# A change to a kernel

A Trainium2 kernel in Tile. Each change is traced through the code before it is run; then its result is given, and at the end why.

## The inputs

From the reference program:

~~~python
D_MODEL = 2048
BATCH = 1
SEQ = 256
DEPTH = 1
MIX_WIDTH = D_MODEL
SB_HEADS = 8
SB_HEAD_DIM = 128
SB_WIDTH = SB_HEADS * SB_HEAD_DIM
SB_BLOCK = 128
SSD_HEADS = 16
SSD_HEAD_DIM = 64
SSD_WIDTH = SSD_HEADS * SSD_HEAD_DIM
SSD_GROUPS = 2
SSD_STATE = 128
SSD_CONV = 4
SSD_CHUNK = 128
SSD_CONV_DIM = SSD_WIDTH + 2 * SSD_GROUPS * SSD_STATE
IN_PROJ_DIM = 3 * SB_WIDTH + SSD_WIDTH + SSD_CONV_DIM + SSD_HEADS
PEER_HEADS = 8
PEER_N_KEYS = 128
PEER_N_EXPERTS = PEER_N_KEYS * PEER_N_KEYS
PEER_KEY_DIM = 256
PEER_HALF = PEER_KEY_DIM // 2
PEER_TOPK = 16
PEER_TOKEN_BLOCK = 128
RMS_EPS = 1e-6
kernel_name = "hymba_sb_ssd_peer_block"
_drawn_inputs = setup_inputs
def setup_inputs(seed: int = 0) -> dict:
    key = jax.random.key(seed)
    ks = jax.random.split(key, 20)
    f32 = jnp.float32
    nrm = lambda k, shape, sc: jax.random.normal(k, shape, f32) * sc
    gain = lambda k, shape: 1.0 + 0.02 * jax.random.normal(k, shape, f32)
    dt0 = jnp.exp(jax.random.uniform(ks[8], (DEPTH, SSD_HEADS), f32, float(np.log(1e-3)), float(np.log(1e-1))))
    return {
        "x": jax.random.normal(ks[0], (BATCH, SEQ, D_MODEL), f32),
        "attn_norm": gain(ks[1], (DEPTH, D_MODEL)),
        "w_in": nrm(ks[2], (DEPTH, D_MODEL, IN_PROJ_DIM), D_MODEL ** -0.5),
        "sb_q_norm": gain(ks[3], (DEPTH, SB_HEAD_DIM)),
        "sb_k_norm": gain(ks[4], (DEPTH, SB_HEAD_DIM)),
        "conv_w": nrm(ks[5], (DEPTH, SSD_CONV, 1, SSD_CONV_DIM), SSD_CONV ** -0.5),
        "conv_b": nrm(ks[6], (DEPTH, SSD_CONV_DIM), 0.02),
        "dt_bias": jnp.log(jnp.expm1(dt0)),
        "a_log": jnp.log(jax.random.uniform(ks[9], (DEPTH, SSD_HEADS), f32, 1.0, 16.0)),
        "d_skip": gain(ks[10], (DEPTH, SSD_HEADS)),
        "sb_out_norm": gain(ks[11], (DEPTH, SB_WIDTH)),
        "ssd_out_norm": gain(ks[12], (DEPTH, SSD_WIDTH)),
        "w_out": nrm(ks[13], (DEPTH, MIX_WIDTH, D_MODEL), MIX_WIDTH ** -0.5),
        "ffn_norm": gain(ks[14], (DEPTH, D_MODEL)),
        "peer_query": nrm(ks[15], (DEPTH, D_MODEL, PEER_HEADS * PEER_KEY_DIM), D_MODEL ** -0.5),
        "peer_sub_keys": nrm(ks[16], (DEPTH, PEER_HEADS, 2, PEER_N_KEYS, PEER_HALF), PEER_HALF ** -0.5),
        "peer_down": nrm(ks[17], (DEPTH, PEER_N_EXPERTS, D_MODEL), D_MODEL ** -0.5),
        "peer_up": nrm(ks[18], (DEPTH, PEER_N_EXPERTS, D_MODEL), (PEER_HEADS * PEER_TOPK) ** -0.5),
    }
def setup_inputs(seed=0):
    import zlib
    import numpy as np
    out = dict(_drawn_inputs(seed))
    spreads = {}
    factors = {'attn_norm': 2.771,
     'sb_q_norm': 8.0,
     'sb_k_norm': 8.0,
     'conv_b': 4.12,
     'd_skip': 176.818,
     'sb_out_norm': 17.598,
     'ssd_out_norm': 16.497,
     'ffn_norm': 31.361}
    for name, (base, spread) in spreads.items():
        noise = np.random.default_rng([zlib.crc32(name.encode()), seed]).standard_normal(out[name].shape)
        drawn = base * np.exp(spread * noise) if base else spread * noise
        out[name] = __import__('jax').numpy.asarray(drawn.astype(out[name].dtype))
    for name, factor in factors.items():
        out[name] = (out[name] * factor).astype(out[name].dtype)
    return out
~~~

## The kernel

This version passes the check below. Parts that the changes do not touch are left out, as marked.

~~~python
from contextlib import ExitStack
import concourse.bass as bass
import concourse.tile as tile
from concourse import mybir
from concourse._compat import with_exitstack
F32 = mybir.dt.float32
F32R = mybir.dt.float32r
BF = mybir.dt.bfloat16
HF = mybir.dt.float16
I32 = mybir.dt.int32
U32 = mybir.dt.uint32
AF = mybir.ActivationFunctionType
OP = mybir.AluOpType
AX = mybir.AxisListType
PSUM = bass.MemoryType.PSUM
P = 128
T = 256
D = 2048
ND = D // P
H = 8
SH = 16
NK = 128
TOPK = 16
EPS = 1e-6
CAP = 80.0
NEG = -3.0e38
RUNS = [(a, TOPK // (a + 1)) for a in range(8)]
NCAND = sum(n for _, n in RUNS) + 8
C_ATTN = 0
C_FFN = 16
C_QN = 32
C_KN = 33
C_CW = 34
C_CB = C_CW + 48
C_SBO = C_CB + 12
C_SSO = C_SBO + 8
C_DSK = C_SSO + 8
NCOLS = C_DSK + 8
K_ID = 0
K_ONE = 128
K_NEG1 = 256
K_NT = 384
K_TU = 512
K_M = 640
K_MN = 1024
K_EPS = 1408
K_1 = 1409
K_I50 = 1410
K_ST = K_I50 + NCAND
NST = 64
K_MK = K_ST + NST
K_CP = K_MK + 3
K_BT = K_CP + 9 * P
K_HV = K_BT + 9 * P
K_LO = K_HV + P
NCONST = K_LO + 2
NE = NK * NK
NDN = 16
NSC = NK - NDN
SPC = (15, 15, 10, 10, 6, 6, 6, 6, 22)
CAPS = (17, 17, 12, 12, 7, 7, 7, 7, 25)
LC = len(CAPS) - 1
BASE = [sum(CAPS[:k]) for k in range(LC + 1)]
SIDES = (((0, 1), (2, 3)), ((0, 3), (2, 1)), ((0, 2), (1, 3)))
PHASE = (0, 0, 0, 0, 1, 1, 2, 2)
NTS = sum(CAPS)
NDT = SPC[0] + SPC[1]
NTH = sum(SPC[2:LC])
NTD = NTS - sum(SPC)
GENERAL = True
LOOK = 2
AHEAD = 5
LOOKT = 3
BUFD = (4, 6, 7)
LOOK2 = 1
G2T = 4
GX = 3
CR = 2.0
CLAG = 2
IR = 1.0
ILAG = 2
YR = 2
YC = 2
YT = 16
GR = 1.0
KP = 0
GW = 3
GLAG = 1
ZLAG = 4
OLAG = 7
TF = 10
XZ = 12
HU = 3
GU = 5
DU = 7
DN = 30
NE0 = 8
NPG = 4
YF = 3
HNP = 16
YP = 3
FR = (0.2, 0.35)
FLAG = 6
DLAG = 5
DLOOK = 4
RES0 = 14
NA = 4
TD = -3
HY = 1
FILL = (0,) * 16
PLP = 3
NCX = 2
NCY = 2
EV = 1
EF = (3, 1)
LP = 5
SDG = 5
XW = (1, 5)
XS = (4, 12)
XP = 0
CL = (1, 5, 16)
XQ = 3
SHA = 0.0
SHB = 0.0
SHC = 0.0
NRAW = 3
NHI = 3
NLO = 2
FIRST = 5
DSC = 5
PACE = ("dve", "pool", "act", "sp")
DKQ = 3
@with_exitstack
def tile_block(ctx: ExitStack, tc: tile.TileContext, xT, w_f, w_v, w_dt, w_o, w_q, sk, dnt, down, up,
               cols, hcols, cst, sel, sel2_, out):
    nc = tc.nc
    cp = ctx.enter_context(tc.tile_pool(name="cp", bufs=1))
    st = ctx.enter_context(tc.tile_pool(name="st", bufs=2))
    wk = ctx.enter_context(tc.tile_pool(name="wk", bufs=2))
    ps = ctx.enter_context(tc.tile_pool(name="ps", bufs=3, space=PSUM))
    dr = ctx.enter_context(tc.tile_pool(name="dr", bufs=1, space=bass.MemoryType.DRAM))
    def rot(name, tag, n, dt=F32):
        return cp.tile([P, n], dt, tag=tag, bufs=1, name=name)
    big = [rot(f"big{k}", f"b{k}", 4096) for k in range(4)]
    colt = rot("colt", "colt", NCOLS + 35)
    ident = rot("ident", "ident", P)
    misc = rot("misc", "misc", 2 + NCAND)
    iota = cp.tile([P, NK, G2T], BF, name="iota")
    gi = cp.tile([P, 5, T], BF, tag="gi", bufs=1, name="gi")
# ... lines 150 to 153 left out
    h_dram = dr.tile([P, ND, T], F32, name="h_dram")
    g_dram = dr.tile([NE + P, T], F32, name="g_dram")
    zd_dram = dr.tile([NDN * P, T], F32, name="zd_dram")
    hn_dram = dr.tile([P, 2 * ND * T], F32, name="hn_dram")
# ... lines 158 to 164 left out
    def slot(i, off=0, n=4096):
        return big[i][:, off:off + n]
    def oslot(i, off=0, n=4096):
        return odd[:, i * 4096 + off:i * 4096 + off + n]
    def w3(ap, b):
        return ap.rearrange("p (a b) -> p a b", b=b)
# ... lines 171 to 173 left out
    def ps_mm(name, shape=(P, T)):
        return ps.tile(list(shape), F32, tag="mm", bufs=3, name=name)
    def ps_at(name, shape=(P, T)):
        return ps.tile(list(shape), F32, tag="at", bufs=2, name=name)
    def ps_ms(name, shape=(P, T)):
        return ps.tile(list(shape), F32, tag="ms", bufs=3, name=name)
    def wtile(shape, name, dt=F32):
        return wk.tile(shape, dt, tag="w", bufs=6, name=name)
    def wide(name, shape=(P, 2 * T), dt=F32):
        return wk.tile(list(shape), dt, tag="v", bufs=2, name=name)
# ... lines 184 to 189 left out
    def raw_tile(name):
        return st.tile([P, 1024], F32, tag="raw", bufs=NRAW, name=f"raw_{name}")
    bufs = {"raw": NRAW, "hi": NHI, "lo": NLO}
    def split(raw, name, th="hi", tl="lo"):
        hi = st.tile([P, 1024], F32R, tag=th, bufs=bufs[th], name=f"hi_{name}")
        lo = st.tile([P, 1024], F32R, tag=tl, bufs=bufs[tl], name=f"lo_{name}")
        marks["act"] = nc.scalar.activation(hi, raw, AF.Copy).ins
        lo_count[0] += share[0]
        pool = lo_count[0] >= 1
        lo_count[0] -= pool
        eng = nc.gpsimd if pool else nc.vector
        marks["pool" if pool else "dve"] = eng.tensor_tensor(lo, raw, hi.bitcast(F32), op=OP.subtract).ins
        return hi, lo
    def load(src, name):
        raw = raw_tile(name)
        marks["sp"] = nc.sync.dma_start(raw, src).ins
        return split(raw, name)
    n_plain = [0]
    def load_plain(src, name, go):
        n = len(items)
        def get():
            tag = ("raw", "hi")[n_plain[0] % 2]
            n_plain[0] += 1
            raw = st.tile([P, 1024], F32, tag=tag, bufs=bufs[tag], name=f"raw_{name}")
            marks["sp"] = nc.sync.dma_start(raw, src).ins
            return raw
        fetches[n] = get
        items.append(((lambda: (fetched.pop(n),)), go))
    def mm_plain(acc, raw, mv, k):
        for j in range(8):
            marks["pe"] = nc.tensor.matmul(acc, raw[:, j * P:(j + 1) * P], mv[:, k * 8 + j, :], start=(k + j == 0), stop=(k * 8 + j == ND - 1)).ins
            if fine[0] and j in (1, 4, 6):
                work()
    def after(n, fn):
        due.append([n, fn])
    def tick():
        with ExitStack() as es:
            for k in PACE:
                if k in marks:
                    es.enter_context(tc.issue_after(marks[k]))
            work()
    def work():
        for g in list(bg):
            if next(g, "end") == "end":
                bg.remove(g)
        for e in list(due):
            e[0] -= 1
            if e[0] <= 0:
                due.remove(e)
                e[1]()
    def drain(g):
        for _ in g:
            pass
        if g in bg:
            bg.remove(g)
# ... lines 245 to 247 left out
    def stream(items, upto=None, only=None):
        n = len(items) if upto is None else upto
        i = stream.pos
        while i < n:
            for k in range(i, i + AHEAD):
                if k in fetches:
                    fetched[k] = fetches.pop(k)()
                elif k not in fetched and k not in loaded:
                    break
            for k in range(i, min(i + 1 + look[0], only or len(items))):
                if k not in loaded:
                    loaded[k] = items[k][0]()
            items[i][1](*loaded.pop(i))
            i += 1
            tick()
        stream.pos = i
# ... lines 264 to 266 left out
    def mm_half(acc, ah, al, hf, hi, lo, start, stop):
        for j in range(8):
            d = hf * 8 + j
            w = hi[:, j * P:(j + 1) * P]
            nc.tensor.matmul(acc, w, ah[:, d, :], start=(start and j == 0), stop=False)
            nc.tensor.matmul(acc, w, al[:, d, :], start=False, stop=False)
            if fine[0] and j % 4 == 3:
                work()
        for j in range(8):
            d = hf * 8 + j
            nc.tensor.matmul(acc, lo[:, j * P:(j + 1) * P], ah[:, d, :], start=False, stop=(stop and j == 7))
    def add_proj(src, get_h, name, done, order=(0, 1), get_acc=ps_mm, loader=None, keep=None):
        keep = {} if keep is None else keep
        for k in order:
            def go(hi, lo, k=k):
                if "acc" not in keep:
                    keep["acc"] = get_acc(name)
                    keep["n"] = 0
                ah, al = get_h()
                keep["n"] += 1
                mm_half(keep["acc"], ah, al, k, hi, lo, keep["n"] == 1, keep["n"] == 2)
                if keep["n"] == 2:
                    done(keep["acc"])
            if loader:
                items.append(((lambda k=k: loader(k)), go))
            else:
                items.append(((lambda k=k: load(src[:, k * 8:k * 8 + 8, :], f"{name}_{k}")), go))
        return keep
    def split_wide(dst_h, dst_l, src, eng):
        nc.scalar.activation(dst_h, src, AF.Copy)
        eng.tensor_tensor(dst_l, src, dst_h.bitcast(F32), op=OP.subtract)
    def split_gain(dst_h, dst_l, src, gain):
        nc.scalar.activation(dst_h, src, AF.Copy, scale=gain)
        nc.vector.scalar_tensor_tensor(dst_l, src, gain, dst_h.bitcast(F32), op0=OP.mult, op1=OP.subtract)
    def inv_rms(r, acc, n):
        nc.scalar.activation(r, acc, AF.Sqrt, bias=eps_c[0:r.shape[0]], scale=1.0 / n)
        nc.vector.reciprocal(r, r)
# ... lines 304 to 344 left out
    R = slice(0, SH)
    R3 = slice(0, 96)
    def parts3(dst, src):
        nc.vector.tensor_copy(dst[0:SH, :], src)
        nc.vector.tensor_tensor(t3f[R, :], src, dst[0:SH, :], op=OP.subtract)
        nc.vector.tensor_copy(t3[R, :], t3f[R, :])
        nc.vector.tensor_copy(dst[32:32 + SH, :], t3[R, :])
        nc.vector.tensor_tensor(t3f[R, :], t3f[R, :], t3[R, :], op=OP.subtract)
        nc.vector.tensor_copy(dst[64:64 + SH, :], t3f[R, :])
    def load_x(i):
        nc.sync.dma_start(xt[:, 2 * i:2 * i + 2, :], xT[:, 2 * i:2 * i + 2, :])
# ... lines 356 to 371 left out
    def x_stats():
        acc = ps_ms("xss")
        for q in range(4):
            nc.tensor.matmul(acc, ones, sqw[0][:, q * T:(q + 1) * T], start=(q == 0), stop=(q == 3))
        inv_rms(xinv, acc, D)
        nc.gpsimd.iota(oslot(1, 0, NK * G2T).bitcast(I32).rearrange("p (a b) -> p a b", b=G2T),
                       pattern=[[1, NK], [0, G2T]], base=0, channel_multiplier=0)
        nc.gpsimd.tensor_copy(iota.rearrange("p a b -> p (a b)"), oslot(1, 0, NK * G2T).bitcast(I32))
    def get_x():
        return xh, xl
    def xbc_done(f, acc):
        if f == 0:
            after(XQ, lambda: (x_stats(), xbc_evac(0, acc)))
        elif f == 1:
            after(XQ - 1, lambda: xbc_evac(1, acc))
        else:
            if f == 2:
                share[0] = SHA
            xbc_evac(f, acc)
    def xbc_evac(f, acc):
        xp = wide(f"xp{f}", (P, T + 3))
        nc.gpsimd.memset(xp[:, 0:3], 0.0)
        nc.vector.tensor_tensor(xp[:, 3:T + 3], acc, xinv, op=OP.mult)
        cv = wtile([P, T], f"cv{f}")
        cw = C_CW + 4 * f
        nc.scalar.activation(cv, xp[:, 3:T + 3], AF.Identity, bias=colt[:, C_CB + f:C_CB + f + 1], scale=colt[:, cw + 3:cw + 4])
        for j in range(3):
            nc.vector.scalar_tensor_tensor(cv, xp[:, j:j + T], colt[:, cw + j:cw + j + 1], cv, op0=OP.mult, op1=OP.add)
        nc.scalar.activation(xbc[:, f, :], cv, AF.Silu)
    for f in range(12):
        add_proj(w_f[16 + f], get_x, f"xb{f}", lambda acc, f=f: xbc_done(f, acc))
    def dt_load(k):
        raw = raw_tile(f"dt{k}")
        nc.gpsimd.memset(raw, 0.0)
        nc.scalar.dma_start(w3(raw, P)[:, :, 0:SH], w_dt[:, k * 8:k * 8 + 8, :])
        return split(raw, f"dt{k}")
# ... lines 408 to 527 left out
    def dt_done(acc):
        gens["ssd"] = ssd(acc)
        share[0] = SHB
        bg.append(gens["ssd"])
    add_proj(None, get_x, "dt", dt_done, loader=dt_load)
    def kq_sums(f0):
        j = f0 // 4
        for g in range(4):
            nc.tensor.matmul(gens["kqss"][32 * g:32 * g + 32, :], strip[:, 31 - j:63 - j], z_sb[:, (f0 + g) % 8, :],
                             start=(j == 0), stop=(j == 3), tile_position=(0, 32 * g))
    def kq_done(f, acc):
        if f == 0:
            gens["kqss"] = ps_ms("kqss")
        nc.vector.tensor_tensor(kq[:, f, :], acc, xinv, op=OP.mult)
        nc.scalar.activation(z_sb[:, f % 8, :], kq[:, f, :], AF.Square)
        if f % 4 == 3:
            after(DKQ, lambda: kq_sums(f - 3))
        if f == 15:
            gens["att"] = attention()
            bg.append(gens["att"])
    for f in range(16):
        add_proj(w_f[f], get_x, f"kq{f}", lambda acc, f=f: kq_done(f, acc))
    def attention():
        nc.vector.tensor_scalar(gq, colt[:, C_QN:C_QN + 1], colt[:, C_KN:C_KN + 1], P ** -0.5, op0=OP.mult, op1=OP.mult)
        for _ in range(DKQ + 1):
            yield
        while gens["ssd"] in bg:
            yield
        inv_rms(r16, gens["kqss"], P)
# ... lines 557 to 578 left out
        W = [w3(a, 384) for a in aw]
        A = [w3(a, 384) for a in ab_]
        def qn(h):
            bc = ps_at(f"qb{h}")
            nc.tensor.matmul(bc, sel2[:, h * P:(h + 1) * P], r163, start=True, stop=True)
            nc.vector.scalar_tensor_tensor(kq[:, 8 + h, :], kq[:, 8 + h, :], gq, bc, op0=OP.mult, op1=OP.mult)
        def logits(h):
            lg = ps_at(f"lg{h}", (P, 384))
            nc.tensor.matmul(lg[:, 0:T], kq[:, h, 0:P], kq[:, 8 + h, :], start=True, stop=True)
            nc.tensor.matmul(lg[:, T:384], kq[:, h, P:T], kq[:, 8 + h, P:T], start=True, stop=True)
            w = W[h // 4][:, h % 4, :]
            nc.vector.scalar_tensor_tensor(w[:, 0:T], lg[:, 0:T], invk[:, h:h + 1], mn_c[:, 0:T], op0=OP.mult, op1=OP.add)
            nc.vector.scalar_tensor_tensor(w[:, T:384], lg[:, T:384], invk[:, 16 + h:17 + h], mn_c[:, 0:P], op0=OP.mult, op1=OP.add)
        def keep_logs(g):
            nc.scalar.activation(ab_[g], aw[g], AF.Abs)
            nc.scalar.activation(ab_[g], ab_[g], AF.Exp, scale=-1.0)
            nc.scalar.activation(ab_[g], ab_[g], AF.Ln, bias=one_c)
            nc.vector.scalar_tensor_tensor(ab_[g], aw[g], 0.0, ab_[g], op0=OP.max, op1=OP.add)
        def later(h):
            w = W[h // 4][:, h % 4, :]
            a = A[h // 4][:, h % 4, :]
            l2 = ps_at(f"lt{h}", (P, 384))
            nc.tensor.matmul(l2, nt_c, a, start=True, stop=False)
            nc.tensor.matmul(l2[:, P:T], neg1, a[:, T:384], start=False, stop=True)
            nc.vector.tensor_tensor(w, w, l2, op=OP.add)
        def weigh(h):
            w = W[h // 4][:, h % 4, :]
            oo = ps_ms(f"oo{h}")
            nc.tensor.matmul(oo, v_sb[:, 0, h * P:(h + 1) * P], w[:, 0:T], start=True, stop=False)
            nc.tensor.matmul(oo[:, P:T], v_sb[:, 1, h * P:(h + 1) * P], w[:, T:384], start=False, stop=True)
            nc.vector.tensor_copy(oT[:, h, :], oo)
# ... lines 610 to 629 left out
        for h in range(0, H, 2):
            while f"v{h // 4}" not in gens:
                yield
            weigh(h)
# ... lines 634 to 638 left out
    def v_item(cc, d2):
        def go(hi, lo):
            if d2 == 0:
                gens["va"] = [ps_mm(f"v{cc}{tt}", (P, 512)) for tt in range(2)]
            va = gens["va"]
            for tt in range(2):
                for part, mv in ((xh, hi), (xl, hi), (xh, lo)):
                    for j in range(2):
                        d = 2 * d2 + j
                        nc.tensor.matmul(va[tt], part[:, d, tt * P:(tt + 1) * P], mv[:, j * 512:(j + 1) * 512],
                                         start=(d2 == 0 and j == 0 and part is xh and mv is hi),
                                         stop=(d == ND - 1 and mv is lo))
            if d2 == 7:
                for tt in range(2):
                    nc.scalar.activation(v_sb[:, tt, cc * 512:(cc + 1) * 512], va[tt], AF.Copy, scale=xcol[:, tt:tt + 1])
                gens[f"v{cc}"] = True
        items.append((lambda: load(w_v[cc, :, 2 * d2:2 * d2 + 2, :], f"v{cc}{d2}"), go))
    for cc in range(2):
        for d2 in range(8):
            v_item(cc, d2)
    def z_done(f, acc):
        if f == 0:
            gens["mhl"] = None
        nc.vector.tensor_tensor(z_sb[:, f, :], acc, xinv, op=OP.mult)
        nc.scalar.activation(z_sb[:, f, :], z_sb[:, f, :], AF.Silu)
        nc.vector.tensor_tensor(yT[:, f, :], yT[:, f, :], z_sb[:, f, :], op=OP.mult)
        g = f // 4
        if f % 4 == 0:
            gens[f"s{g}"] = mix(yT, range(4 * g, 4 * g + 4), C_SSO, 8, f"s{g}")
        next(gens[f"s{g}"])
        if f % 4 == 3:
            bg.append(gens[f"s{g}"])
    def mhl():
        if gens.get("mhl") is None:
            gens["mhl"] = rot("mhl", "hn", 8192, F32R)
        return gens["mhl"]
# ... lines 675 to 705 left out
    for f in range(8):
        add_proj(w_f[28 + f], get_x, f"z{f}", lambda acc, f=f: z_done(f, acc))
    def get_mix():
        return w3(mhl()[:, 0:4096], T), w3(mhl()[:, 4096:8192], T)
    def hg():
        if "hg" not in gens:
            gens["hg"] = rot("hg", "lo", 8192)
        return w3(gens["hg"][:, 0:4096], T)
# ... lines 714 to 733 left out
    for d in range(FIRST):
        add_proj(w_o[d], get_mix, f"wo{d}", lambda acc, d=d: wo_done(d, acc), order=(1,), keep=firsts[d])
    for d in range(FIRST, ND):
        add_proj(w_o[d], get_mix, f"wo{d}", lambda acc, d=d: wo_done(d, acc))
    def rest(n):
        for _ in range(n):
            yield
# ... lines 741 to 780 left out
    def q_done(hc, acc):
# ... lines 782 to 786 left out
        def scores():
# ... lines 788 to 799 left out
            if hc % 4 == 3 or hc == 13:
# ... lines 801 to 804 left out
                if hc == 15:
                    bg.append(listing())
        after(DSC, scores)
    def get_hn():
        return w3(gens["hnl"][:, 0:4096], T), w3(gens["hnl"][:, 4096:8192], T)
    def dn_done(i, acc):
        ge = wtile([P, T], f"ge{i}")
        nc.scalar.activation(ge, acc, AF.Gelu)
        after(SDG, lambda: nc.sync.dma_start(zd_dram[i * P:(i + 1) * P, :], ge))
    def dense(i):
        keep = {}
        for k in range(2):
            def go(raw, k=k):
                if k == 0:
                    keep["acc"] = ps_mm(f"dn{i}")
                mm_plain(keep["acc"], raw, xt, k)
                if k:
                    dn_done(i, keep["acc"])
            load_plain(dnt[i][:, k * 8:k * 8 + 8, :], f"dn{i}_{k}", go)
    def query(hc):
        keep = {}
        for k in range(2):
            def go(raw, k=k):
                if k == 0:
                    keep["acc"] = ps_mm(f"pq{hc}")
                mm_plain(keep["acc"], raw, hg(), k)
                if k:
                    q_done(hc, keep["acc"])
            load_plain(w_q[hc][:, k * 8:k * 8 + 8, :], f"pq{hc}_{k}", go)
    n_fill = 0
    for hc in range(16):
# ... lines 836 to 841 left out
        def pairs(v):
            v = v.rearrange("p t (h c) k -> p t h c k", c=2)
            return v[:, :, hs, 0, :], v[:, :, hs, 1, :]
        def heads(v):
            return v.rearrange("p (t h) k -> p t h k", t=2)[:, :, hs, :]
# ... lines 847 to 856 left out
        def both(v):
            return v.rearrange("p (t h) k -> p t h k", t=2)[:, :, h, :]
# ... lines 859 to 891 left out
    def bfs(o, n):
        return s1[:, o:o + n * NK // 2].bitcast(BF).rearrange("p (a b) -> p a b", b=NK)
# ... lines 894 to 904 left out
    idx_t = cp.tile([P, 2 * NTS + NTD + 1], I32, name="idx")
# ... lines 906 to 909 left out
    TT, TS = nc.vector.tensor_tensor, nc.vector.tensor_scalar
    def list_consts():
        nc.gpsimd.tensor_copy(iota_c, iota50.unsqueeze(2).to_broadcast([P, NCAND, TOPK]))
        nc.gpsimd.dma_start(s1[:, 0:1152].bitcast(BF), cst[:, K_CP:K_HV])
        nc.gpsimd.dma_start(s1[:, 1152:1280].bitcast(BF), cst[:, K_M:K_M + 2 * P])
        nc.gpsimd.dma_start(s1[:, 1280:1344].bitcast(BF), cst[:, K_HV:K_LO])
        nc.gpsimd.dma_start(lop, cst[:, K_LO:K_LO + 2])
    def at(v, n=NK):
        return v.unsqueeze(1).to_broadcast([P, n, G2T])
    def counts(cnt):
# ... lines 920 to 923 left out
        while t0 < T or q:
            credit += CR
            while q and q[0][0] <= step - CLAG:
                _, t, B, O = q.pop(0)
                for k in range(G2T):
                    nc.tensor.matmul(cnt[:, t // 64, :], B[:, :, k], O[:, :, k], start=(t % 64 + k == 0), stop=(t % 64 + k == 63))
            while t0 < T and credit >= 1 and len(q) < 5:
                credit -= 1
                if (t0 // G2T) % 3 == 2:
                    w = wide(f"cBO{t0}", (P, 2, NK, G2T), BF)
                    B, O = w[:, 0], w[:, 1]
                else:
                    B, O = wtile([P, NK, G2T], f"cB{t0}", BF), wtile([P, NK, G2T], f"cO{t0}", BF)
# ... lines 937 to 1077 left out
    def inverse(ip):
# ... lines 1079 to 1082 left out
        while c0 < NK or q:
            credit += IR
            while q and q[0][0] <= step - ILAG:
                _, c, B, A, A2 = q.pop(0)
                for k in range(G2T):
                    nc.tensor.matmul(ip, B[:, :, k], A[:, 1, :, k], start=(c + k == 0), stop=False)
                    nc.tensor.matmul(ip, B[:, :, k], A2[:, :, k], start=False, stop=(c + k == NK - 1))
            while c0 < NK and credit >= 1 and len(q) < 2:
                credit -= 1
                cs = slice(c0, c0 + G2T)
                B = wtile([P, NK, G2T], f"iB{c0}", BF)
                A2 = wtile([P, NTS, G2T], f"iA{c0}", BF)
                A = wide(f"iA{c0}", (P, 2, NTS, G2T), BF)
# ... lines 1096 to 1104 left out
    def gates():
        def onehots(t0):
            ts_ = slice(t0, t0 + G2T)
            B = wtile([P, NK, G2T], f"B_{t0}", BF)
            O = wtile([P, NK, G2T], f"O_{t0}", BF)
            A = wide(f"A_{t0}", (P, 2, NK, G2T), HF)
            TT(B, iota, at(i2T[:, ts_]), op=OP.is_equal)
            TT(O, iota, at(i1T[:, ts_]), op=OP.is_equal)
            nc.gpsimd.tensor_tensor(B, B, at(pT[:, ts_]), op=OP.mult)
            TT(A, O.unsqueeze(1).to_broadcast([P, 2, NK, G2T]), gT[:, :, ts_].unsqueeze(2).to_broadcast([P, 2, NK, G2T]), op=OP.mult)
            return t0, B, A
        def products(t0, B, A):
# ... lines 1117 to 1123 left out
            if o == P - G2T:
                h = t0 // P
                def put(c):
                    cs = slice(16 * c, 16 * c + 16)
                    nc.sync.dma_start(g_dram[0:NE].rearrange("(i p) t -> p i t", p=P)[:, cs, h * P:(h + 1) * P],
                                        gbuf[c // 2][:, c % 2 * 16:c % 2 * 16 + 16, :])
                gens["put"] = [lambda c=c: put(c) for c in (4, 5, 6, 7, 0, 1, 2, 3)]
                gens["last"] = h
        credit = 0.0
        q = []
        t0 = 0
        while t0 < T or q:
            if gens.get("put"):
                gens["put"].pop(0)()
                yield from rest(GW if t0 < T else GX)
                continue
            credit += GR
            while q and (len(q) > GLAG or t0 == T):
                products(*q.pop(0))
            while t0 < T and credit >= 1:
                credit -= 1
                q.append(onehots(t0))
                t0 += G2T
            yield
        while gens.get("put"):
            gens["put"].pop(0)()
            yield from rest(GX)
    def gated(n):
        while not gens.get("last") or len(gens["put"]) > n:
            work()
    def prepare():
        z = wtile([P, T], "zrow")
        nc.gpsimd.memset(z, 0.0)
        nc.gpsimd.dma_start(g_dram[NE:NE + P, :], z)
        for k in range(HNP):
            yield from rest(YP)
            c = slice(8192 // HNP * k, 8192 // HNP * (k + 1))
            nc.sync.dma_start(hn_dram[:, c], gens["hnl"][:, c].bitcast(F32))
# ... lines 1162 to 1168 left out
    def mixed(*runs):
        return [j for _, j in sorted(((i + 0.5 + 0.01 * r) / len(run), j) for r, run in enumerate(runs) for i, j in enumerate(run))]
# ... lines 1171 to 1193 left out
    def regions():
        lo_t = rot("raws", "lo", 8192)
        ring.extend(lo_t[:, 2048 * k:2048 * (k + 1)] for k in range(4))
    def pump(most=99):
        while most and pos[0] < len(gathers):
            what, j = gathers[pos[0]]
            if not ring:
                return
            where[what, j] = ring.pop(0)
            pos[0] += 1
            most -= 1
# ... lines 1205 to 1209 left out
    def row(what, j):
        return where[what, j]
    def release(what, j):
        ring.append(where.pop((what, j)))
        pump()
    def zh(n, w=P):
        if n < 4:
            return part["xa"][:, 3584 + P * n:3584 + P * n + w]
        if n < XZ:
            return part["zr"][:, P * (n - 4):P * (n - 4) + w]
        n -= XZ
        if n == 0:
            gated(2)
        if n < 32:
            return held("zh", "b0")[:, P * n:P * n + w]
        return held("zh2", "b1")[:, P * (n - 32):P * (n - 32) + w]
    def held(name, tag, dt=F32):
        if name not in part:
            part[name] = rot(name, tag, 4096, dt)
        return part[name]
    def zc(r):
        if r < 16:
            return held("zc", "xb")[:, T * r:T * (r + 1)]
        return part["xa"][:, 2048 + T * (r - 16):2048 + T * (r - 15)]
    def zd(j):
        n = dn_of[j]
        o = max(NTH - XZ - 32, 0) * P + sum(T if kind[i] == LC else P for i, m in dn_of.items() if m < n)
        return held("zh2", "b1")[:, o:o + (T if kind[j] == LC else P)]
    def hbuf():
        return held("hb", "b1", F32R).rearrange("p (x d t) -> p x d t", x=2, d=ND)
    def keep_tokens(k, c):
        a, b = SIDES[PHASE[k]][k % 2]
        ds = slice(4 * c, 4 * c + 4)
        for p in range(2):
            dst_ = hbuf()[:, p, ds, :].rearrange("p d (q t) -> p d q t", q=2)
            src = get_hn()[p][:, ds, :].rearrange("p d (q t) -> p d q t", q=4)[:, :, a:b + 1:b - a, :]
            if KP:
                nc.gpsimd.tensor_copy(dst_, src)
            else:
                nc.scalar.activation(dst_, src, AF.Copy)
    def hnt(p):
        gated(6 - 2 * p)
        return held(f"hnt{p}", f"b{p + 2}", F32R)
    def dcol(k, n=1):
        if "dsc" not in gens:
            gens["dsc"] = cp.tile([P, 8 * NDT + 128], F32, tag="gi", bufs=1, name="dsc")
        return gens["dsc"][:, NDT * k:NDT * (k + n)]
    def fetch_gate(dst, j, w):
        nc.gpsimd.indirect_dma_start(out=dst, out_offset=None, in_=g_half if w == P else g_dram,
                                     in_offset=bass.IndirectOffsetOnAxis(ap=idx[:, 1, j:j + 1], axis=0))
    pgs = []
    forming = []
    def pg_slot():
        while not pgs:
            forming.pop(0)[1]()
        return pgs.pop(0)
    def halves(k, v):
        a, b = SIDES[PHASE[k]][k % 2]
        return v[:, 64 * a:64 * a + 64], v[:, 64 * b:64 * b + 64]
    tcount = [0]
    def turned(tp, name, mark=False):
        tcount[0] += 1
        tag = ("hi", "lo", "hi")[tcount[0] % 3]
        w = st.tile([P, 1024], F32R, tag=tag, bufs=bufs[tag], name=name)
        hi, lo = w[:, 0:512], w[:, 512:1024]
        a = nc.scalar.activation(hi, tp, AF.Copy).ins
        d = nc.vector.tensor_tensor(lo, tp, hi.bitcast(F32), op=OP.subtract).ins
        if mark and "hnt" in gens:
            marks["act"], marks["dve"] = a, d
        return hi, lo
    zbank = []
    def unit_t(k, r):
        keep = {}
        j = BASE[k] + r
        a, b = sorted(SIDES[PHASE[k]][k % 2])
        def tokens(p, d):
            if b - a > 1:
                return hbuf()[:, p, d, :]
            return get_hn()[p][:, d, 64 * a:64 * a + P]
        def pre(s):
            tp = ps_mm(f"tp{j}_{s}", (P, 512))
            for dd in range(2):
                d = 2 * s + dd
                for i in range(2):
                    nc.tensor.transpose(tp[:, (2 * dd + i) * P:(2 * dd + i + 1) * P], row("down", j + i)[:, d * P:(d + 1) * P], ident)
            if s == 7:
                for i in range(2):
                    release("down", j + i)
            return turned(tp, f"t{j}_{s}", True)
        def go(hi, lo, s):
            if s == 0:
                if len(zbank) < DU:
                    zbank.append(ps_ms(f"z{j}", (P, 512)))
                else:
                    zbank.append(zbank[-2])
                keep["z"] = zbank[-1]
            z = keep["z"][:, 0:T]
            for dd in range(2):
                d = 2 * s + dd
                wh, wl = hi[:, dd * T:(dd + 1) * T], lo[:, dd * T:(dd + 1) * T]
                nc.tensor.matmul(z, tokens(0, d), wh, start=(d == 0), stop=False)
                nc.tensor.matmul(z, tokens(0, d), wl, start=False, stop=False)
                nc.tensor.matmul(z, tokens(1, d), wh, start=False, stop=(d == ND - 1))
            if s % 2 and last_b.get((k, r)) is not None:
                gated(0)
                with tc.issue_after(marks["act"]):
                    keep_tokens(last_b[k, r], s // 2)
            if s == 7 and (k, r) == ts_[TD][1:]:
                formed.extend(sorted(dn_of, key=lambda j: PHASE[kind[j]] if kind[j] < LC else 1))
            if s == 7:
                zt = wtile([P, T], f"zt{j}")
                nc.scalar.activation(zt, z, AF.Gelu)
                def back():
                    zT = keep["z"][:, T:2 * T]
                    for i in range(2):
                        nc.tensor.transpose(zT[:, i * P:(i + 1) * P], zt[:, i * P:(i + 1) * P], ident)
                    dst_ = zh(th_of[j], T)
                    a_, b_ = SIDES[PHASE[k]][k % 2]
                    if a_ < b_:
                        nc.scalar.activation(dst_, zT, AF.Copy)
                    else:
                        v, s_ = [x.rearrange("p (i h t) -> p i h t", i=2, h=2) for x in (dst_, zT)]
                        for h in range(2):
                            nc.scalar.activation(v[:, :, h, :], s_[:, :, 1 - h, :], AF.Copy)
                    formed.append(j)
                    formed.append(j + 1)
                after(ZLAG, back)
        return [((lambda s=s: pre(s)), (lambda hi, lo, s=s: go(hi, lo, s))) for s in range(8)]
    formed = []
    def unit_c(r):
        keep = {}
        def pre(s):
            tp = ps_mm(f"tc{r}_{s}", (P, 512))
            for dd in range(4):
                d = 4 * s + dd
                nc.tensor.transpose(tp[:, dd * P:(dd + 1) * P], row("down", BASE[LC] + r)[:, d * P:(d + 1) * P], ident)
            if s == 3:
                release("down", BASE[LC] + r)
            return turned(tp, f"c{r}_{s}")
        def go(hi, lo, s):
            if s == 0 and r == 0:
                part["xa"] = rot("xa2", "xa", 4096)
                ring.append(part["xa"][:, 0:2048])
                pump()
            if s == 0:
                keep["z"] = ps_ms(f"zc{r}")
            z = keep["z"]
            ah, al = get_hn()
            for dd in range(4):
                d = 4 * s + dd
                wh, wl = hi[:, dd * P:(dd + 1) * P], lo[:, dd * P:(dd + 1) * P]
                nc.tensor.matmul(z, wh, ah[:, d, :], start=(d == 0), stop=False)
                nc.tensor.matmul(z, wh, al[:, d, :], start=False, stop=False)
                nc.tensor.matmul(z, wl, ah[:, d, :], start=False, stop=(d == ND - 1))
            if s == 3:
                nc.scalar.activation(zc(r), z, AF.Gelu)
                formed.append(BASE[LC] + r)
        return [((lambda s=s: pre(s)), (lambda hi, lo, s=s: go(hi, lo, s))) for s in range(4)]
    d_list = sorted(d_of, key=d_of.get)
    prepped = [0]
    def d_prep(n):
        j = d_list[n]
        if n % 4 == 0:
            gens["otv"] = wide(f"ot{n}", (P, 4, P), F32R)
        o = gens["otv"][:, n % 4, :]
        gens[f"ot{n}"] = o
        pg = pg_slot()
        dcol(0)
        fetch_gate(pg[:, 0:P], j, P)
        def find():
            TS(pg[:, P:T], pg[:, 0:P], 0.0, None, op0=OP.is_gt)
            nc.vector.tensor_reduce(dcol(0)[:, n:n + 1], pg[:, 0:P], axis=AX.X, op=OP.add)
            nc.vector.scalar_tensor_tensor(pg[:, 0:P], pg[:, P:T], 1.0, iota[:, :, 0], op0=OP.mult, op1=OP.mult, accum_out=dcol(7)[:, n:n + 1])
            after(OLAG, turn_)
        def turn_():
            if "otb" not in gens:
                gens["otb"] = ps_ms("otb", (P, 512))
            ot = gens["otb"][:, n % 4 * P:(n % 4 + 1) * P]
            nc.tensor.transpose(ot, pg[:, P:T], ident)
            nc.scalar.activation(o, ot, AF.Copy)
            pgs.append(pg)
        after(DLAG, find)
        prepped[0] = n + 1
    def xbank():
        if "xb" not in gens:
            gens["xb"] = [ps_at(f"xt{k}", (P, 512)) for k in range(2)]
        gens["xb"].append(gens["xb"].pop(0))
        return gens["xb"][-1]
    def begin():
        while due:
            work()
        gens["oa"] = [[mk(f"out{tt}{dc}", (P, 512)) for dc, mk in enumerate(mks)]
                      for tt, mks in enumerate(((ps_mm, ps_ms, ps_ms, ps_ms), (ps_mm, ps_mm, ps_at, ps_at)))]
        stage[0] = 1
        marks.pop("pool", None)
        kept = held("zh2", "b1")[:, 3072:4096]
        nc.scalar.activation(kept, part["zr"], AF.Copy)
        part["zr"] = kept
        gens["x3"] = st.tile([P, 1024], F32R, tag="raw", bufs=NRAW, name="x3")
        v = rot("rows_hn", "hn", 8192)
        ring.extend(v[:, 2048 * k:2048 * (k + 1)] for k in range(4))
        pump()
    def unit_d(k, r):
        j = BASE[k] + r
        n = d_of[j]
        def pre(c):
            xe = xbank()
            for p in range(2):
                nc.tensor.matmul(xe, gens[f"ot{n}"], hnt(p)[:, 2048 * k + 512 * c:2048 * k + 512 * (c + 1)],
                                 start=(p == 0), stop=(p == 1))
            return (xe,)
        def go(xe, c):
            rw = row("down", j)[:, c * 512:(c + 1) * 512]
            nc.vector.scalar_tensor_tensor(rw, rw, 1.0, xe, op0=OP.mult, op1=OP.mult, accum_out=dcol(3, 4)[:, 4 * n + c:4 * n + c + 1])
            if c == 0 and n + DLOOK < NDT:
                d_prep(n + DLOOK)
            if c == 3:
                release("down", j)
                if n == NDT - 1:
                    sums()
                if n % 4 == 3 or n == NDT - 1:
                    m = n // 4 * 4
                    ms = slice(m, n + 1)
                    dga, dz, dsv = [dcol(k) for k in range(3)]
                    nc.vector.tensor_reduce(dz[:, ms], dcol(3, 4)[:, 4 * m:4 * n + 4].rearrange("p (n c) -> p n c", c=4), axis=AX.X, op=OP.add)
                    nc.scalar.activation(dz[:, ms], dz[:, ms], AF.Gelu)
                    TT(dsv[:, ms], dz[:, ms], dga[:, ms], op=OP.mult)
        return [((lambda c=c: pre(c)), (lambda xe, c=c: go(xe, c))) for c in range(4)]
    def turn_hn():
        for p in range(2):
            for tt in range(2):
                for c in range(4):
                    tp = ps_at(f"hnt{p}{tt}{c}", (P, 512))
                    for i in range(4):
                        d = 4 * c + i
                        o = 4096 * p + d * T + tt * P
                        nc.tensor.transpose(tp[:, i * P:(i + 1) * P], gens["hnl"][:, o:o + P].bitcast(F32), ident)
                    o = 2048 * tt + 512 * c
                    nc.scalar.activation(hnt(p)[:, o:o + 512], tp, AF.Copy)
                    yield
    multiplied = set()
    stage = [0]
    def fetch_form(j):
# ... lines 1453 to 1461 left out
        def multiply():
            if not sparse[j]:
                z = zd(j)
                if k < 4:
                    TT(z, pg[:, 0:P], zr[:, k % 2 * P:k % 2 * P + P], op=OP.mult)
                elif k < LC:
                    for h, (g, v) in enumerate(zip(halves(k, pg), halves(k, zr))):
                        TT(z[:, 64 * h:64 * h + 64], g, v, op=OP.mult)
                else:
                    TT(z, pg, zr, op=OP.mult)
                pgs.append(zr)
            elif k < 4:
                TT(zh(th_of[j]), zh(th_of[j]), pg[:, 0:P], op=OP.mult)
            elif k < LC:
                z = zh(th_of[j])
                for h, g in enumerate(halves(k, pg)):
                    TT(z[:, 64 * h:64 * h + 64], z[:, 64 * h:64 * h + 64], g, op=OP.mult)
            else:
                z = zc(j - BASE[LC])
                TT(z, z, pg, op=OP.mult)
            pgs.append(pg)
            multiplied.add(j)
        return multiply
    def form():
        done_ = 0
        credit = 0.0
        step = 0
        while done_ < NTH + SPC[LC] + NTD or forming:
            step += 1
            while forming and forming[0][0] <= step - FLAG:
                forming.pop(0)[1]()
            if formed:
                credit = min(credit + FR[stage[0]], 2.0)
                j = min(formed, key=order.index)
                if credit >= 1 and len(pgs) >= (1 if sparse[j] else 2):
                    credit -= 1
                    formed.remove(j)
                    forming.append((step, fetch_form(j)))
                    done_ += 1
            yield
    for _, k, r in cs_:
        items.extend(unit_c(r))
        gathers.append(("down", BASE[k] + r))
    t_mark = len(items)
    u_mark = []
    dus = [unit_d(k, r) for _, k, r in ds_]
    left = list(range(DN))
    for i, (_, k, r) in enumerate(ts_):
        u_mark.append(len(items))
        u = unit_t(k, r)
        gathers += [("down", BASE[k] + r + x) for x in range(2)]
        more = 2 if (i - DU) * (DN - len(ts_) + DU) % (len(ts_) - DU) < DN - len(ts_) + DU else 1
        for x in range(more if i >= DU else 0):
            n = left.pop(0)
            gathers.append(("down", d_list[n]))
            u[8 * x:8 * x + 4] = [v for p in zip(u[8 * x:8 * x + 4], dus[n]) for v in p]
        items.extend(u)
    d_mark = len(items)
    runs = [list(range(BASE[k], BASE[k] + CAPS[k])) for k in range(LC + 1)]
    ncs = (CAPS[LC] - NCX - NCY, NCX, NCY)
    order = []
    phase = []
    for f in range(3):
        c = runs[LC][sum(ncs[:f]):sum(ncs[:f + 1])]
        own = [[j for j in runs[k] if j not in order] for k in range(LC) if PHASE[k] == f]
        if f < 2:
            order += [c[0], *mixed(*own, c[1:-1]), c[-1]]
        else:
            order += [c[0], *mixed(own[0], own[1][:-3], c[1:]), *own[1][-3:]]
        phase += [f] * (len(order) - len(phase))
    on = [(0, 1) if kind[j] == LC else (kind[j] % 2,) for j in order]
    pieces = [(n, hf) for n in range(NTS) for hf in range(2)]
    for f in range(3):
        b = len(phase) - phase[::-1].index(f)
        a = b - (2 if f < 2 else 3)
        pieces[2 * a:2 * b] = [(n, hf) for hf in range(2) for n in range(a, b)]
    ends = {}
    starts = {}
    for i, (n, hf) in enumerate(pieces):
        for tt in on[n]:
            ends[phase[n], tt, hf] = i
            starts.setdefault((phase[n], tt, hf), i)
    pw = {}
    spent = []
    halves_of = {}
    def plain(n):
        return order[n] in runs[2][:NE0]
    def split_p(n):
        if n >= NTS or n in pw:
            return
        j = order[n]
        k = kind[j]
        f = phase[n]
        if k < 2 and sparse[j]:
            ph = wtile([P, T], f"p{n}", F32R)[:, 0:P]
            TS(ph, iota[:, :, 0], dcol(7)[:, d_of[j]:d_of[j] + 1], None, op0=OP.is_equal)
            pw[n] = (ph, None)
            return
        while j not in multiplied:
            work()
        src = zd(j) if not sparse[j] else zh(th_of[j]) if k < LC else zc(j - BASE[LC])
        if plain(n):
# ... lines 1564 to 1585 left out
    def p_cuts(src, k, f):
        if f == 0:
            return [(slice(0, T), src)]
        cuts = []
        for o, (a, b) in enumerate(SIDES[f] if k == LC else SIDES[f][k % 2:k % 2 + 1]):
            o *= P
            if a < b:
                cuts.append((slice(o, o + P), w3(src, 64)[:, a:b + 1:b - a, :]))
            else:
                cuts += [(slice(o, o + 64), src[:, 64 * a:64 * a + 64]), (slice(o + 64, o + P), src[:, 64 * b:64 * b + 64])]
        return cuts
    def used_up(j):
        halves_of[j] = halves_of.get(j, 0) + 1
        if halves_of[j] == 2:
            spent.append(j)
    def up_load(i):
# ... lines 1602 to 1608 left out
        hi = st.tile([P, 1024], F32R, tag=th, bufs=bufs[th], name=f"hi_up{n}_{hf}")
        lo = st.tile([P, 1024], F32R, tag=tl, bufs=bufs[tl], name=f"lo_up{n}_{hf}") if tl else gens["x3"]
# ... lines 1611 to 1618 left out
    def sums():
        gens["ob"] = [rot(f"ob{k}", f"b{2 + k}", 4096) for k in range(2)]
        for k in range(4):
            nc.sync.dma_start(htv()[:, 4 * k:4 * k + 4, :], h_dram[:, 4 * k:4 * k + 4, :])
    def htv():
        return w3(gens["ob"][1], T)
    def residual(tt, c):
        for d in range(4 * c, 4 * c + 4):
            nc.tensor.matmul(gens["oa"][tt][c][:, (d % 4) * P:(d % 4 + 1) * P], htv()[:, d, tt * P:(tt + 1) * P], ident,
                             start=False, stop=False)
    def obuf(tt, dc, n=1, k=1):
        o = (tt * 4 + dc) * 512
        return gens["ob"][k][:, o:o + n * 512]
# ... lines 1632 to 1654 left out
    def up_go(i, hi, lo):
        n, hf = pieces[i]
        oa = gens["oa"]
        while spent:
            release("up", spent.pop(0))
        for m, _ in pieces[i + 1:i + 1 + LP]:
            split_p(m)
# ... lines 1662 to 1676 left out
        if f < 2:
            if i == max(ends[f, tt, hf] for tt in range(2)):
                after(EV, lambda: turn(f, hf))
        else:
            for tt in range(2):
                if i == ends[f, tt, hf]:
                    for c in range(2):
                        after(EF[tt], lambda tt=tt, dc=2 * hf + c: finish(tt, dc))
    def finish(tt, dc):
        o = obuf(tt, dc)
        nc.vector.tensor_tensor(o, gens["oa"][tt][dc], o, op=OP.add)
        store(tt, dc)
    ups = [((lambda i=i: up_load(i)), (lambda hi, lo, i=i: up_go(i, hi, lo))) for i in range(2 * NTS)]
    items.extend(ups)
    gathers.extend(("up", order[n]) for n in dict.fromkeys(n for n, _ in pieces))
    def store(tt, dc):
        for k, q in enumerate(SIDES[-1][tt]):
            (nc.scalar if k else nc.sync).dma_start(out[64 * q:64 * q + 64, dc * 512:(dc + 1) * 512], obuf(tt, dc)[64 * k:64 * k + 64])
    def rest_tile(i):
# ... lines 1696 to 1705 left out
        for c0 in range(0, NK, G2T):
            B = wide(f"rest_B{c0}", (P, NK, G2T), BF)
# ... lines 1708 to 1772 left out
    for d in range(ND):
        for k in range(2):
            if d == XS[k]:
                loaded[k] = split(first[k], f"first{k}")
        gain = colt[:, C_ATTN + d:C_ATTN + d + 1]
        if d >= ND - XP:
            xg = wtile([P, T], f"xg{d}")
            nc.gpsimd.tensor_scalar(xg, xt[:, d, :], gain, None, op0=OP.mult)
            nc.gpsimd.tensor_copy(xh[:, d, :], xg)
            nc.gpsimd.tensor_tensor(xl[:, d, :], xg, xh[:, d, :].bitcast(F32), op=OP.subtract)
        else:
            split_gain(xh[:, d, :], xl[:, d, :], xt[:, d, :], gain)
    def squares():
        for q in range(4):
            xq = xt_t[:, 1024 * q:1024 * (q + 1)]
            nc.scalar.activation(sqw[q], xq, AF.Square)
            if q:
                nc.vector.tensor_tensor(sqw[0], sqw[0], sqw[q], op=OP.add)
            if q > 1:
                yield
    bg.append(squares())
    for k, n in enumerate(CL):
        after(n, lambda k=k: load_consts(k))
    stream(items, wo_mark)
    drain(gens["att"])
    drain(gens["s0"])
    stream(items, wo_mid)
    drain(gens["s1"])
    stream(items, s1_mark)
    bg.append(prepare())
    stream(items, s1_end - LOOK)
    while "listed" not in gens:
        work()
    look[0] = LOOKT
    part["zr"] = raw_tile("zr")
    stream(items, u_mark[HU])
    pg_all = [t[:, T * k:T * (k + 1)] for t in [raw_tile(f"small{k}") for k in range(2)] for k in range(4)]
    gens["hnt"] = turn_hn()
    bg.append(gens["hnt"])
    stream(items, u_mark[GU])
    while gens["hnt"] in bg:
        work()
    pgs.extend(pg_all[:NPG])
    gens["form"] = form()
    bg.append(gens["form"])
    for n in range(DLOOK):
        after(1 + 6 * n, lambda n=n: d_prep(n))
    stream(items, d_mark, d_mark)
    pgs.extend(pg_all[NPG:])
    begin()
    look[0] = LOOK2
    stream(items)
    while due:
        work()
    if GENERAL:
        part["rest"] = [rot(f"rest_{t}", t, 4096, dt) for t, dt in (("b0", F32), ("b1", F32), ("xa", F32R), ("xb", F32R), ("b2", F32))]
        n_rest = nc.values_load(nr_i[0:1, 0:1], min_val=0, max_val=NK)
        with tc.For_i(0, n_rest, 1) as i:
            rest_tile(i)
def _layout(x, attn_norm, w_in, sb_q_norm, sb_k_norm, conv_w, conv_b, dt_bias, a_log, d_skip,
            sb_out_norm, ssd_out_norm, w_out, ffn_norm, peer_query, peer_sub_keys, peer_down, peer_up):
    import numpy as np
    a = {k: np.asarray(v) for k, v in locals().items() if k != "np"}
    def tiles(w):
        return w.reshape(ND, P, -1, P).transpose(2, 1, 0, 3)
    def col(v):
        return v.reshape(-1, P).T
    w = a["w_in"][0]
    z0, b0, t0 = 3072, 4096, 5632
    r = {}
    r["xT"] = a["x"][0].reshape(T, ND, P).transpose(2, 1, 0)
    r["w_f"] = np.concatenate([tiles(w[:, 1024:2048]), tiles(w[:, 0:1024]), tiles(w[:, b0:t0]), tiles(w[:, z0:b0])])
    r["w_v"] = w[:, 2048:3072].reshape(ND, P, 2, 512).transpose(2, 1, 0, 3)
    r["w_dt"] = w[:, t0:].reshape(ND, P, SH).transpose(1, 0, 2)
    r["w_o"] = tiles(a["w_out"][0])
    r["w_q"] = tiles(a["peer_query"][0])
    r["sk"] = a["peer_sub_keys"][0].reshape(16, NK, P).transpose(2, 0, 1)
    r["down"] = a["peer_down"][0].reshape(NK, NK, D)
    r["dnt"] = a["peer_down"][0].reshape(NK, NK, ND, P)[NSC:].transpose(0, 3, 2, 1)
    r["up"] = a["peer_up"][0].reshape(NK, NK, D)
    cw = a["conv_w"][0][:, 0, :].reshape(4, 12, P).transpose(2, 1, 0).reshape(P, 48)
    r["cols"] = np.concatenate([col(a["attn_norm"][0]), col(a["ffn_norm"][0]), col(a["sb_q_norm"][0]), col(a["sb_k_norm"][0]),
                                cw, col(a["conv_b"][0]), col(a["sb_out_norm"][0]), col(a["ssd_out_norm"][0]),
                                col(np.repeat(a["d_skip"][0], 64))], axis=1)
    r["hcols"] = np.stack([a["dt_bias"][0], a["a_log"][0]], axis=1)
    one = np.ones((P, P), np.float32)
    strict = np.triu(one, 1)
    c = np.zeros((P, NCONST), np.float32)
    c[:, K_ID:K_ID + P] = np.eye(P, dtype=np.float32)
    c[:, K_ONE:K_ONE + P] = 1.0
    c[:, K_NEG1:K_NEG1 + P] = -1.0
    c[:, K_NT:K_NT + P] = -np.tril(one)
    c[:, K_TU:K_TU + P] = np.triu(one)
# ... lines 1866 to 1890 left out
def kernel(**inputs):
    import concourse.bacc as bacc
    from concourse.bass_utils import run_bass_kernel_spmd
    arrays = _layout(**inputs)
    nc = bacc.Bacc("TRN2", target_bir_lowering=False, num_devices=1)
    args = {k: nc.dram_tensor(f"in_{k}", v.shape, F32, kind="ExternalInput").ap() for k, v in arrays.items()}
    o = nc.dram_tensor("out_0", (T, D), F32, kind="ExternalOutput").ap()
    with tile.TileContext(nc) as tc:
        tile_block(tc, out=o, **args)
    res = run_bass_kernel_spmd(nc, [{f"in_{k}": v for k, v in arrays.items()}], core_ids=[0])
    return res.results[0]["out_0"].reshape(1, T, D)
~~~

## The check

Each version is built for the chip and then run in the instruction-level simulator with its race detector on. The run must end, and the outputs must be finite and agree with the reference within bounds. A version can fail by a data race, a semaphore race, a deadlock, NaN or inf, wrong values, a read of memory that it has not written, or a refusal by the build. The simulator fills memory that was never written with NaN and refuses most reads of bytes that still belong to an earlier tile. Tile gives a tile its slot at its first write; tiles of one tag take their slots in the order in which the code first writes them, while other ready work may be reordered; a deadlock over slots is found when the kernel is built. The race detector takes semaphore waits and drains, with what follows from them, as order. Queue order serves between TensorE's matmuls and transposes, except in the row-tile case below; on another engine it does not order a compute instruction's write after an earlier compute instruction's read, whatever the distance. It also counts as data races, when nothing orders them, two engines on one PSUM bank and 32-partition quadrant, reads included; two matmuls from different row tiles of one tiling mode into one bank and quadrant; and two Pool instructions in which different Q7 cores both read or both write the same 16 partitions, the cores being counted from each operand's start partition. A wait on an engine's compute instruction covers its earlier compute instructions. Most reads of SBUF or PSUM bytes last written under another tensor's name are refused, padding included.

## Change 1, to the kernel above

~~~diff
--- before.py
+++ after.py
@@ -1396,6 +1396,7 @@
         gens["xb"].append(gens["xb"].pop(0))
         return gens["xb"][-1]
     def begin():
+        settle_owed()
         while due:
             work()
         gens["oa"] = [[mk(f"out{tt}{dc}", (P, 512)) for dc, mk in enumerate(mks)]
@@ -1506,6 +1507,17 @@
     u_mark = []
     dus = [unit_d(k, r) for _, k, r in ds_]
     left = list(range(DN))
+    owed = []
+    def settle_owed():
+        while owed:
+            owed.pop(0)()
+    def joint(t, v):
+        def go(hi, lo):
+            t[1](hi, lo)
+            settle_owed()
+            r = v[0]()
+            owed.append(lambda: v[1](*r))
+        return t[0], go
     for i, (_, k, r) in enumerate(ts_):
         u_mark.append(len(items))
         u = unit_t(k, r)
@@ -1514,7 +1526,7 @@
         for x in range(more if i >= DU else 0):
             n = left.pop(0)
             gathers.append(("down", d_list[n]))
-            u[8 * x:8 * x + 4] = [v for p in zip(u[8 * x:8 * x + 4], dus[n]) for v in p]
+            u[4 * x:4 * x + 4] = [joint(t, v) for t, v in zip(u[4 * x:4 * x + 4], dus[n])]
         items.extend(u)
     d_mark = len(items)
     runs = [list(range(BASE[k], BASE[k] + CAPS[k])) for k in range(LC + 1)]
~~~

### Trace

1. Hunks in order.
   - Hunk 1: `begin()` first calls `settle_owed()`. It touches whatever `unit_d` go is still owed: xbank banks, a row slot, `dcol`.
   - Hunk 2: adds `owed`, `settle_owed` and `joint(t, v)`. A joint item keeps t's pre. Its go runs t's go, then the owed go of the previous d piece, then this d piece's pre (matmuls into an "at" bank from `gens[f"ot{n}"]`), and owes its go.
   - Hunk 3: the slices `u[8*x:8*x+4]`, interleaved, become `u[4*x:4*x+4]`, joined. A unit with two d's has 8 items instead of 16.

2. Slices and counts. SPC[2:8] = 10,10,6,6,6,6 sums to 44, so a `ts_` of pairs has 22 units. `more` tests `(i-7)*15 % 15 < 15`, always true, so units 7..21 take two d's each, 30 = DN. x=0 fills u[0:4] and x=1 fills u[4:8]. All 8 are joint and no d piece is lost. `u_mark[3]` and `u_mark[5]` lie before unit 7 and do not move. This place closes.

3. xbank. Is a bank overwritten before its reader? At each joint go the owed go, which reads the previous `xe`, is traced before the new pre. `xbank()` alternates two tiles, so a bank is rewritten only after its reader is in the trace, and Tile orders the pair. Closed by `settle_owed()` standing ahead of `v[0]()`.

4. Row slots. The printed sources before `begin()` are four slots from `regions` and one from `xa2`. With a, b, d, e for a unit, the five hold a, b, d, e, a'. The pre of s=7 runs in the lookahead at item j4 and releases a and b, so b' and d' enter; the owed go at j4 releases d, so e' enters. The next unit's s=0 pre comes at j5 and finds a' and b'. e is released at the next j0. Five suffice. Closed.

5. hi/lo buffers. The window i..i+3 now holds four t pieces. `turned` uses tags hi, lo, hi over 3 + 2 slots. Units before 7 already form exactly this sequence with LOOKT = 3: of four consecutive tiles, at most three are hi and at most two lo. It fits.

6. Tail. The last joint item owes c=3 of n=29. `begin()` runs it before `while due`, so the release, `sums()` and the last `dz` reduction are traced before up items. The hnt readers in pre are traced before `sums()` takes b2 and b3. Closed.

7. Work counts. `d_prep`, `find` and `turn_` are paced by `after`, which counts `work()` calls, one per stream item. The new stream has half as many items per d. Is `ot` still written before pre reads it? The writer is `nc.scalar.activation(o, ot, AF.Copy)` in `turn_`. The reader is `nc.tensor.matmul(xe, gens[f"ot{n}"], ...)` in pre.

8. Steady state. `d_prep(n+4)` runs in the owed go of c=0, at joint item 4n+1 counted from unit 7. `find` comes at the 5th tick (after item 4n+5) and `turn_` 7 later (after item 4n+12). pre of n+4 comes at item 4n+16. The margin is positive, so n = 4..29 close.

9. First four preps. Before `stream(items, d_mark, d_mark)`, `after(1 + 6 * n, ...)` registers them. Number items from u_mark[5] as 0, with tick #k following item k-1. Since `work` iterates over a copy of `due`, a new entry is not decremented in the tick that makes it.
   - n=0: prep #1, find #6, turn_ #13.
   - n=1: prep #7, find #12, turn_ #19.
   - n=2: prep #13, find #18, turn_ #25.
   - n=3: prep #19, find #24, turn_ #31.

   Units 5 and 6 are items 0..15, and unit 7 starts at item 16.

10. New readers. n=0 pre is in go of item 16, before #17: written at #13, good. n=1 is at item 20, before #21: written at #19, good. n=2 is at item 24, traced before tick #25, while its `turn_` fires in #25. The first matmul piece of n=2 reads `ot2` before anything writes it. n=3 reads at items 28, 29 and 30, and its `turn_` fires at #31 after item 30, so three pieces read early.

11. Comparison with the passing code, to test the count. There d pieces sit at items 17, 25, 33, 41, pulled three earlier by lookahead: 14, 22, 30, 38. The writes #13, #19, #25, #31 precede all of them. The numbering agrees with a version that passes, its tightest margin being n=0.

12. Can extra `work()` calls close the gap? `fine[0]` calls sit only in `mm_half` and `mm_plain`, not here. `split_p` is reached only from up items. `gated` loops only while puts remain. `hnt(1)` passed `gated(4)` inside the `turn_hn` generator, where a nested `work()` would re-enter a running generator, so at most 4 puts remained there, about tick 9 from u_mark[3]. One put leaves per GX = 3 work calls, so about 12 further calls finish them, near the start of unit 5. At most a few extra calls could fall in items 0..4, and n=3 needs three. `ts_` and `last_b` are not printed; nothing printed supplies them dependably, and `joint` adds none.

13. What those reads meet. For n=2, `o` is slice 2 of the wide tile `ot0`, whose slot is taken when n=0 writes. Slice 2 is still unwritten under that name, and tag "v" slots held earlier wide tiles (`A_...`, `cBO...`), so the bytes are old data of another tile. For n=3, `d_prep(4)` runs in item 17, before `d_prep(3)` at #19, so `otv` is already `ot4`; its first writer is `turn_` of n=4 at #29, after item 28 has read it. Later writes are traced after the reads, so Tile orders them as write-after-read and does not make the reads wait.

14. Weighing. Slots, banks, row ring and tail close. The fault is the missing lead of `turn_` over pre for n=2 and n=3, fixed by trace order on every schedule. The forecast is a refused read of unwritten or foreign bytes at the first xe matmul of n=2; NaN is only a lesser reading of the same fault.

Verdict before the run: it reads memory that it has not written, or goes out of bounds (chance of passing: 5 in 100).

### Result

The version read memory that it had not written, or went out of bounds.

~~~text
RuntimeError: Attempt to read data for sbuf tensor ot0_10918 (id: 1177) accessed memory that's potentially conflicting with
  - A_248_9871 (line 183, id: 1111)
~~~

## Trying a fix

Step 10, with step 13, found this fault. `ot0_10918` is the wide tile whose slice 2 the first n=2 matmul reads unwritten, and `A_248_9871` is the gates' earlier tile in that slot. The `1 + 6 * n` pacing must fit pieces now four items apart.

~~~diff
--- before.py
+++ after.py
@@ -1829,5 +1829,5 @@
     bg.append(gens["form"])
     for n in range(DLOOK):
-        after(1 + 6 * n, lambda n=n: d_prep(n))
+        after(1 + 4 * n, lambda n=n: d_prep(n))
     stream(items, d_mark, d_mark)
     pgs.extend(pg_all[NPG:])
~~~

Preps at #1, #5, #9, #13 put `turn_` at #13, #17, #21, #25, before the reads at items 16, 20, 24, 28; `d_prep(3)` now precedes `d_prep(4)`, so `ot0` stays its tile. The new risk is `pg_slot`: at #13 three of four slots are held, so one is free or in `forming`. Later preps also find at most two held. Forming gets fewer slots, which `split_p` makes up by calling `work`; hidden faults in left-out lines remain possible. Chance of passing: 72 in 100.

The patched version passed the check.

The pass confirms that the new spacing gives every start-up piece its lead; the patched version was not run on a chip. It cures the fault and keeps the joined items. It gives up slots for `form` early in start-up: between calls 9 and 17 three preps hold one, where spacing 6 held two, and within call 13 `d_prep(3)` takes the fourth before `turn_` of n=0 returns its own. At item 17 both spacings hold three, and in change 1 spacing 6 in effect held four from item 21 to call 31. By count `1 + 5 * n` would also serve (13, 18, 23, 28). "so `ot0` stays its tile" is false: before the patch piece 3 used `ot4`.

## Why change 1 failed

The deciding rule, from the check's text, is that the simulator refuses most reads of bytes still belonging to an earlier tile, this matmul's among them; in Tile, order between writer and reader follows the trace. Before the change, eight stream items per d piece kept each `turn_` ahead of its first matmul, although the lookahead pulled that matmul three items earlier. By the code a chip is harmed too: the matmul would use stale bytes as its token selector.

The trace in hindsight. The forecast was right. Step 10 decided it, and the recount agrees with it and with step 11 for the passing kernel, where the eight items per d piece kept the margin. Steps 2, 4 and 12 lean on lists or functions that are not fully printed (`ts_`, `pump`, `last_b`). Step 12 left open whether extra `work()` calls could rescue n=2; the `ot0` in the message rules out exactly one extra call, which would have left n=3 reading `ot4`. Two extra calls would rescue n=2 but put n=3 in `ot0`, still read too early, so the name alone does not settle which piece read. The second fault, n=3 reading `ot4` early, is not shown by the run; the patched version lacks it, since `d_prep(3)` comes at call 13, before `d_prep(4)` in item 17.

To carry over. When a change alters how many stream items a piece takes, or drops its lookahead, recount every `after` delay that is paced by items, the start-up pieces apart from the steady state, against the first trace-order read.
